# A change to a kernel

A Trainium2 kernel in raw Bass. Each change is traced through the code before it is run; then its result is given, and at the end why.

## The inputs

From the reference program:

~~~python
D_MODEL = 1024
BATCH = 1
SEQ = 256
DEPTH = 2
GRID_W = 64
CTX_LEN = 256
N_MIXERS = 2
N_A_LAYERS = (DEPTH + 1) // 2
N_B_LAYERS = DEPTH // 2
D_FF = 2816
N_MOD = 9
EPS = 1e-6
ROPE_BASE = 10000.0
Q_BLOCK = 128
NEG_INF = -1e30
A_HEADS = 8
A_HEAD_DIM = 64
A_V_DIM = 2 * A_HEAD_DIM
A_QKV_COLS = 3 * A_HEADS * A_V_DIM
A_WIDTH = A_HEADS * A_V_DIM
B_Q_HEADS = 16
B_KV_HEADS = 4
B_HEAD_DIM = 64
B_GROUP = B_Q_HEADS // B_KV_HEADS
B_QKV_COLS = (B_Q_HEADS + 2 * B_KV_HEADS) * B_HEAD_DIM
B_WIDTH = B_Q_HEADS * B_HEAD_DIM
WINDOW = 128
BAND_BLOCK = 128
DEPTH_2 = 1
N_HEADS_DIL = 6
N_HEADS_MOBA = 6
N_HEADS_MEM = 4
N_HEADS_MIX = N_HEADS_DIL + N_HEADS_MOBA + N_HEADS_MEM
HEAD_DIM = D_MODEL // N_HEADS_MIX
W_DIL = N_HEADS_DIL * HEAD_DIM
W_MOBA = N_HEADS_MOBA * HEAD_DIM
W_MEM = N_HEADS_MEM * HEAD_DIM
MIX_WIDTH = W_DIL + W_MOBA + W_MEM
IN_WIDTH = 3 * W_DIL + 3 * W_MOBA + W_MEM
DIL_CONFIGS = ((128, 1), (512, 4), (2048, 16))
MOBA_BLOCK = 256
MOBA_TOPK = 3
def setup_inputs(seed=0):
    out = dict(first_inputs(seed))
    for name, value in second_inputs(seed + 1).items():
        if name != "x":
            out[name + "_2"] = value
    return out
def setup_inputs(seed=0):
    import zlib
    import numpy as np
    out = dict(_drawn_inputs(seed))
    spreads = {}
    factors = {'a_q_gain': 2.822,
     'a_k_gain': 2.705,
     'b_q_gain': 7.103,
     'b_k_gain': 7.031,
     'b_sink': 8.0,
     'qg_dil_2': 5.651,
     'kg_dil_2': 5.344,
     'qg_moba_2': 5.583,
     'kg_moba_2': 5.316,
     'qg_mem_2': 4.609,
     'kg_mem_2': 4.853,
     'g_memtok_2': 3.481,
     'og_dil_2': 15.614,
     'og_moba_2': 15.169,
     'og_mem_2': 20.372,
     'g_ffn_2': 11.875}
    for name, (base, spread) in spreads.items():
        noise = np.random.default_rng([zlib.crc32(name.encode()), seed]).standard_normal(out[name].shape)
        drawn = base * np.exp(spread * noise) if base else spread * noise
        out[name] = jnp.asarray(drawn.astype(out[name].dtype))
    for name, factor in factors.items():
        out[name] = (out[name] * factor).astype(out[name].dtype)
    return out
~~~

## The kernel

This version passes the check below. Parts that the changes do not touch are left out, as marked.

~~~python
from contextlib import ExitStack
import concourse.bass as bass
from concourse import mybir
F32 = mybir.dt.float32
F32R = mybir.dt.float32r
U32 = mybir.dt.uint32
ACT = mybir.ActivationFunctionType
ALU = mybir.AluOpType
AX_X = mybir.AxisListType.X
P = 128
D = 1024
KC = D // P
NT = 256
HALVES = 2
FC = 22
WO_T = 3
R = 4
AHEAD = 3
HEAD = 64
EPS = 1e-6
NEG = -1.0e30
SCALE = HEAD ** -0.5
# ... lines 23 to 30 stand in the diff
TOKENS_PER_GROUP = 4
SMALL = {}
_at = 0
for _name, _n in (("a_q", 1), ("a_k", 1), ("a_sub", 1), ("b_q", 1), ("b_k", 1), ("dil_q", 1), ("dil_k", 1),
                  ("moba_q", 1), ("moba_k", 1), ("mem_q", 1), ("mem_k", 1), ("g_mix", KC), ("g_mem", KC),
                  ("og", KC), ("g_ffn", KC), ("one", 1), ("sink", 16), ("lam", 4 * HEAD), ("c", 2 * KC),
                  ("ada_b", 2 * ADA_CHUNKS)):
    SMALL[_name] = (_at, _n)
    _at += _n
# ... lines 40 to 55 stand in the diff
        def sem(name):
            return ctx.enter_context(nc.semaphore(name))
        KB = 1024
        base = 1152
        raw = sb("raw", [P, R, D], base)
        w_hi = sb("w_hi", [P, R, D], base + 16 * KB, F32R)
        w_lo = sb("w_lo", [P, R, D], base + 32 * KB, F32R)
        X = sb("X", [P, HALVES, KC, NT], base + 48 * KB)
        H = sb("H", [P, HALVES, 2, KC, NT], base + 64 * KB, F32R)
        gates_at = base + 80 * KB
        arena = base + 96 * KB
# ... lines 67 to 73 stand in the diff
        Qc = sb("Qc", [P, KC, NT], arena)
        Kc = sb("Kc", [P, KC, NT], arena + 8 * KB)
# ... lines 76 to 83 stand in the diff
        S = sb("S", [P, 2, PEER_ROWS, P], arena + 8 * KB)
        cand = sb("cand", [P, 2, 8, 256], arena + 24 * KB)
        match = sb("match", [P, 8, TOPK, TOPK], arena + 40 * KB)
# ... lines 87 to 99 left out
        stage_y = sb("stage_y", [P, 2, 512], scratch + 12 * KB)
        stage_z = sb("stage_z", [P, 2, 512], scratch + 16 * KB)
        consts = sb("consts", [P, 4, P], scratch + 20 * KB)
# ... lines 103 to 111 stand in the diff
        idx_T = sb("idx_T", [P, 3, NT], peer_at)
        iota = sb("iota", [P, P], peer_at + 3 * KB)
        spread1 = sb("spread1", [P, 2, TOKENS_PER_GROUP, P], peer_at + 4 * KB)
# ... lines 115 to 117 left out
        pw_hi = sb("pw_hi", [P, 2, NT], peer_at + 4 * KB, F32R)
        pw_lo = sb("pw_lo", [P, 2, NT], peer_at + 6 * KB, F32R)
# ... lines 120 to 130 stand in the diff
        raw_loaded = [sem(f"raw_loaded{s}") for s in range(R)]
        hi_ready = sem("hi_ready")
        lo_ready = sem("lo_ready")
        tile_used = sem("tile_used")
        x_done = sem("x_done")
        sq_ready = sem("sq_ready")
        sq_used = sem("sq_used")
        x_sq_ready = sem("x_sq_ready")
        x_sums_ready = sem("x_sums_ready")
        mem_sums = sem("mem_sums")
        mem_sq = sem("mem_sq")
        rs_ready = sem("rs_ready")
        mem_root = sem("mem_root")
        z_ready = sem("z_ready")
        y_ready = sem("y_ready")
        hh_ready = sem("hh_ready")
        hl_ready = sem("hl_ready")
        silu_done = sem("silu_done")
        a_ready = sem("a_ready")
        act_hi_ready = sem("act_hi_ready")
        act_lo_ready = sem("act_lo_ready")
        dve_chain = sem("dve_chain")
        act_chain = sem("act_chain")
        table_loaded = sem("table_loaded")
        const_made = sem("const_made")
        lam_ready = sem("lam_ready")
        out_stored = sem("out_stored")
        stage_sems = {}
        def of(stage, name):
            key = f"{stage}_{name}"
            if key not in stage_sems:
                stage_sems[key] = sem(key)
            return stage_sems[key]
        def sm(name, c=0, n=1):
            at = SMALL[name][0] + c
            return small[:, at:at + n]
# ... lines 167 to 183 left out
        for name, halves, groups, src, (scale, shift), summed in (
                ("pre0", "LC", whole, x_src("LC"), modulated(0, 0, 1), False),
                ("mix_a", "LC", whole, x_src("LC"), modulated(0, 3, 4), True),
                ("sub_a", "LC", [([c], P) for c in range(KC)], lambda c: Q[:, c, :].rearrange("p (a n) -> p a n", a=2),
                 gain("a_sub", False), False),
                ("post0", "LC", whole, x_src("LC"), modulated(0, 6, 7), True),
# ... lines 190 to 219 left out
        PROJ = {
            "qkv_a": tile_list(("n", 8, "LC", "a_q", True, "Q"), ("n", 8, "LC", "a_k", True, "K"),
                               ("v", 8, "LC", None, False, "V")),
            "qkv_b": tile_list(("n", 2, "LC", "b_k", True, "K2"), ("v", 2, "LC", None, False, "V"),
                               ("n", 8, "L", "b_q", True, "Q")),
# ... lines 225 to 231 left out
        PAIRS = {
            "pair_a": dict(proj="qkv_a", units=[(p, q) for p in range(KC) for q in range(4)], per=4),
# ... lines 234 to 239 stand in the diff
            return (0, 512) if pair == "pair_b" else (0, NT)
        def proj_bank(k):
            return bank[(1, 6, 7)[k % 3]]
        block = ctx.enter_context(nc.Block())
        @block.sync
        def _(sp):
# ... lines 246 to 283 stand in the diff
                sp.wait_ge(of("peer", "out_ready"), c + 1)
                sp.dma_start(out[:, c, :], X[:, 0, c, :]).then_inc(out_stored, 16)
            sp.wait_ge(out_stored, 16 * KC)
        @block.scalar
        def _(act):
            chain = [0]
            def link(ins):
                chain[0] += 1
                ins.then_inc(act_chain, 1)
                act.wait_ge(act_chain, chain[0])
            def split(t, i=0, per=0):
                if isinstance(i, int):
                    t, per = t + per * i, 0
                    if t >= N_TILES:
                        return
                s = t % R
                act.wait_ge(raw_loaded[s], 16 * (t // R + 1) + 16 * (per // R) * i)
                if t >= R or per:
                    act.wait_ge(tile_used, t - R + 1 + per * i)
                nc.scalar.activation(w_hi[:, s, :], raw[:, s, :], ACT.Copy).then_inc(hi_ready, 1)
            def norm(name):
                n = NORMS[name]
                hv = n["halves"]
                def high(c):
                    act.wait_ge(z_ready, n["chunk_at"] + c + 1)
# ... lines 309 to 316 left out
                def root(g):
                    if g >= 2:
                        act.wait_ge(z_ready, n["chunk_at"] + n["groups"][g - 2][0][-1] + 1)
# ... lines 320 to 325 left out
                else:
                    at = 0
# ... lines 328 to 347 left out
            def squares(update, halves, i, q):
                act.wait_ge(x_done, KC * update + q + 1 + 4 * i)
                src = X[:, :, 4 * i + q, :] if halves == "LC" else X[:, 0, 4 * i + q, :]
# ... lines 351 to 375 left out
            def project(stage):
# ... lines 377 to 387 left out
                for k, t in enumerate(tiles):
                    w = width(t["halves"])
                    split(t0 + k + AHEAD)
                    act.wait_ge(tile_used, t0 + k + 1)
# ... lines 392 to 408 left out
            def attend(pair):
                plan = PAIRS[pair]
                units, per = plan["units"], plan["per"]
                diff = pair == "pair_a"
                def exps(u):
                    p, q = units[u]
# ... lines 415 to 430 stand in the diff
                    p, q = units[u]
                    lo, hi = unit_keys(pair, q)
                    act.wait_ge(of(pair, "tr_ready"), u + 1)
                    if p >= 2:
                        act.wait_ge(of(pair, "pv_ready"), p - 1)
                    if diff:
                        to = pT[:, p % 2, :].rearrange("p (k q) -> p k q", k=4)[:, lo // P:hi // P, q * P:(q + 1) * P]
                        ins = nc.scalar.activation(to, bank[4][:, 0:hi - lo].rearrange("p (k q) -> p k q", q=P),
                                                   ACT.Copy)
                    else:
                        nk = hi // P
                        for c in range(2):
                            to = pT[:, p % 2, c * D:c * D + nk * NT].rearrange("p (k q) -> p k q", k=nk)[
                                :, :, q * P:(q + 1) * P]
                            ins = nc.scalar.activation(to, bank[4 + c][:, 0:hi].rearrange("p (k q) -> p k q", q=P),
                                                       ACT.Copy)
                    ins.then_inc(of(pair, "pT_ready"), 1)
                def o_out(p):
                    act.wait_ge(of(pair, "pv_ready"), p + 1)
                    if pair == "pair_b":
                        nc.scalar.activation(H[:, 0, 0, p, :], bank[6 + p % 2][:, 0:NT], ACT.Copy
                                             ).then_inc(of(pair, "o_ready"), 1)
                    elif pair == "pair_a":
                        nc.scalar.activation(Q[:, p, :], bank[6 + p % 2][:, :], ACT.Copy
                                             ).then_inc(of(pair, "o_ready"), 1)
# ... lines 456 to 469 stand in the diff
                        split(FIRST[stage] + q + AHEAD, i, 4)
# ... lines 471 to 477 stand in the diff
            nc.scalar.activation(tiny[:, 4:6], tiny[:, 2:4], ACT.Exp).then_inc(lam_ready, 1)
            for c in range(KC):
                if c >= 2:
                    act.wait_ge(mem_sums, c - 1)
                nc.scalar.activation(stage_z[:, c % 2, 0:NT], mem[:, c, :], ACT.Square, scale=D ** -0.5
                                     ).then_inc(mem_sq, 1)
# ... lines 484 to 489 stand in the diff
            act.dma_start(rope[:, :, :], rope_in).then_inc(table_loaded, 16)
            norm("mix_a")
# ... lines 492 to 500 left out
            act.dma_start(rope[:, :, :], rope_in).then_inc(table_loaded, 16)
            act.dma_start(mask[:, :, :], mask_in).then_inc(table_loaded, 16)
# ... lines 503 to 507 left out
            nc.scalar.activation(H[:, 1, 0, :, :], mem[:, :, :], ACT.Copy).then_inc(mem_split, 1)
            ffn(3, "L", 5)
            act.wait_ge(x_done, 6 * KC)
            act.dma_start(bias[:, :, :, :], bias_in).then_inc(table_loaded, 16)
# ... lines 512 to 518 left out
            act.dma_start(sub[:, :, :], sub_in).then_inc(table_loaded, 16)
# ... lines 520 to 522 left out
            nc.scalar.activation(best_v[:, :, :, :], best_v[:, :, :, :], ACT.Exp).then_inc(of("peer", "exp_ready"), 1)
            for n in range(3):
                act.wait_ge(of("peer", "idx_tr"), n + 1)
                nc.scalar.activation(idx_T[:, n, :], bank[n][:, 0:NT], ACT.Copy).then_inc(of("peer", "idx_ready"), 1)
# ... lines 527 to 560 left out
        def _(dve):
            chain = [0]
            def link(ins):
                chain[0] += 1
                ins.then_inc(dve_chain, 1)
                dve.wait_ge(dve_chain, chain[0])
            def split(t, i=0, per=0):
                if isinstance(i, int):
                    t, per = t + per * i, 0
                    if t >= N_TILES:
                        return
                s = t % R
                dve.wait_ge(hi_ready, t + 1 + per * i)
                nc.vector.tensor_tensor(w_lo[:, s, :], raw[:, s, :], w_hi[:, s, :].bitcast(F32), ALU.subtract
                                        ).then_inc(lo_ready, 1)
            def norm(name):
# ... lines 577 to 579 left out
                def low(c):
                    dve.wait_ge(hh_ready, n["chunk_at"] + c + 1)
                    y = z_buf(c)
                    if n["shift"] is not None:
                        dve.wait_ge(y_ready, n["shifted_at"] + c + 1)
                        y = stage_y[:, c % 2, :]
                    nc.vector.tensor_tensor(h_ap(1, c, hv), cols(y, hv), h_ap(0, c, hv).bitcast(F32), ALU.subtract
                                            ).then_inc(hl_ready, 1)
# ... lines 588 to 595 left out
                            ins = nc.vector.scalar_tensor_tensor(out=cols(z_buf(c), hv), in0=n["src"](c),
                                                                 scalar=n["scale"](c, 0), in1=cols(rs, hv),
                                                                 op0=ALU.mult, op1=ALU.mult)
                        else:
                            ins = nc.vector.tensor_tensor(cols(z_buf(c), hv), n["src"](c), cols(rs, hv), ALU.mult)
# ... lines 601 to 637 left out
            def project(stage):
                tiles = PROJ[stage]
                t0 = FIRST[stage]
                def dest(t):
                    to, c, w = t["to"], t["c"], width(t["halves"])
# ... lines 643 to 646 left out
                def scaled(k):
# ... lines 648 to 654 left out
                    to = stage_y[:, y % 2, 0:w] if t["rope"] else dest(t)
                    nc.vector.scalar_tensor_tensor(out=to, in0=stage_raw[:, k % 2, 0:w], scalar=sm(t["gain"]), in1=rs,
                                                   op0=ALU.mult, op1=ALU.mult).then_inc(of(stage, "y_ready"), 1)
                def second(k):
# ... lines 659 to 664 left out
                    src = bank[4 + z % 2][:, 0:w]
                    if t["kind"] == "v":
                        c = t["c"] + (int(t["to"][1]) if stage == "proj_c" else 0)
                        to = (Vc if stage == "proj_c" else V)[:, 0:w // P, c * P:(c + 1) * P]
# ... lines 669 to 695 left out
            def attend(pair):
                plan = PAIRS[pair]
                units, per = plan["units"], plan["per"]
                diff = pair == "pair_a"
                def maxima(u):
# ... lines 701 to 708 left out
                    for c in range(2):
                        src = bank[2 * b + c][:, 0:n]
                        if diff:
                            ins = nc.vector.tensor_reduce(top[:, c:c + 1], src, AX_X, ALU.max)
                        else:
                            head = 2 * p + c
                            if pair == "pair_b":
                                add, least = mask[:, q, :], sm("sink", head)
                            else:
                                add = bias[:, head, q, :] if head < 12 else zeros[:, 0:NT]
# ... lines 719 to 725 left out
                                            ALU.mult).then_inc(of(pair, "max_ready"), 1)
                def weigh(u):
# ... lines 728 to 749 stand in the diff
                    dve.wait_ge(of(pair, "o_ready"), p + 1)
                    nc.vector.tensor_tensor(H[:, 0, 1, p, :], bank[6 + p % 2][:, 0:NT], H[:, 0, 0, p, :].bitcast(F32),
                                            ALU.subtract).then_inc(of(pair, "ol_ready"), 1)
                if diff:
                    dve.wait_ge(lam_ready, 2)
                    link(nc.vector.tensor_tensor(tiny[:, 6:7], tiny[:, 5:6], tiny[:, 4:5], ALU.subtract))
# ... lines 756 to 770 stand in the diff
                        m = 4 * i + q
                        split(FIRST[stage] + q + AHEAD, i, 4)
                        dve.wait_ge(tile_used, FIRST[stage] + q + 1 + 4 * i)
# ... lines 774 to 779 left out
            nc.vector.memset(tiny[:, 0:1], EPS).then_inc(const_made, 1)
# ... lines 781 to 790 left out
            link(nc.vector.reciprocal(stage_rs[:, 1, 0:NT], stage_rs[:, 1, 0:NT]))
            for c in range(KC):
# ... lines 793 to 809 stand in the diff
                    ins = nc.vector.tensor_scalar(part, part, 1.0, None, ALU.add)
                for which in halved:
# ... lines 812 to 818 stand in the diff
            ffn(0, 0, 2, "LC")
            norm("mix_a")
# ... lines 821 to 835 stand in the diff
            project_out("out_a", 0, "LC")
            norm("post0")
            ffn(1, 0, 8, "LC")
            norm("pre1")
            ffn(2, 1, 2, "LC")
            norm("mix_b")
# ... lines 842 to 847 stand in the diff
            nc.vector.tensor_tensor(H[:, 1, 1, :, :], mem[:, :, :], H[:, 1, 0, :, :].bitcast(F32), ALU.subtract
                                    ).then_inc(mem_split, 1)
# ... lines 850 to 853 left out
            dve.wait_ge(of("pair_c", "o_ready"), KC)
# ... lines 855 to 868 left out
            dve.wait_ge(of("peer_q", "z_ready"), PEER_ROWS)
# ... lines 870 to 954 left out
            dve.wait_ge(tile_used, N_TILES)
            for c in range(KC):
                nc.vector.tensor_tensor(X[:, 0, c, :], X[:, 0, c, :], bank[c // 2][:, (c % 2) * NT:(c % 2 + 1) * NT],
                                        ALU.add).then_inc(of("peer", "out_ready"), 1)
        @block.gpsimd
        def _(pool):
            def norm(name):
                n = NORMS[name]
                for c in range(KC):
                    pool.wait_ge(z_ready, n["chunk_at"] + c + 1)
# ... lines 965 to 974 left out
            pool.wait_ge(of("peer_q", "z_ready"), PEER_ROWS)
# ... lines 976 to 978 left out
        def _(pe):
# ... lines 980 to 984 left out
            def product(to, t, halves, i=0, per=0):
                pe.wait_ge(lo_ready, t + 1 + per * i)
                for k in range(KC):
# ... lines 988 to 993 stand in the diff
                at = n["own_at"]
                for g, (chunks, _) in enumerate(n["groups"]):
                    for c in chunks:
                        pe.wait_ge(sq_ready, at + 1)
                        ins = nc.tensor.matmul(bank[g][:, 0:w], ones, stage_sq[:, (at - n["own_at"]) % 2, 0:w],
                                               start=c == chunks[0], stop=c == chunks[-1])
                        ins.then_inc(sq_used, 1)
                        at += 1
            def open_x_sums():
                nc.tensor.matmul(bank[0][:, :], zeros[:, 0:P], zeros[:, :], start=True, stop=False, skip_group_check=True)
            def x_sum(update, halves, i, q, last=False):
                w = width(halves)
                pe.wait_ge(x_sq_ready, KC * update + q + 1 + 4 * i)
                return nc.tensor.matmul(bank[0][:, 0:w], ones, sq_buf(q, i)[:, 0:w], start=False, stop=last,
                                        skip_group_check=True)
# ... lines 1009 to 1011 left out
            def first_products(name, targets, t0, halves):
                pe.wait_ge(lo_ready, t0 + len(targets))
                w = width(halves)
                for k in range(KC):
                    pe.wait_ge(hl_ready, NORMS[name]["chunk_at"] + k + 1)
                    for n, to in enumerate(targets):
                        ins = passes(to[:, 0:w], (t0 + n) % R, k, h_ap(0, k, halves), h_ap(1, k, halves), k == 0,
                                     k == KC - 1)
                        if k == KC - 1:
                            ins.then_inc(tile_used, 1)
            def ffn(f, name, halves, update):
# ... lines 1023 to 1029 left out
                pe.wait_ge(a_ready, FC * f + FC - 1)
# ... lines 1031 to 1045 left out
            def project(stage, name=None):
# ... lines 1047 to 1050 left out
                for k in range(len(tiles) + 2):
# ... lines 1052 to 1074 left out
                    to = bank[4 + z % 2]
# ... lines 1076 to 1092 left out
            def attend(pair):
                plan = PAIRS[pair]
                units, per, stage = plan["units"], plan["per"], plan["proj"]
                diff = pair == "pair_a"
# ... lines 1097 to 1099 left out
                pe.wait_ge(of(stage, "z_ready"), last["z"])
                q_of = Qc if pair == "pair_c" else Q
                def scores(u):
                    p, q = units[u]
                    lo, hi = unit_keys(pair, q)
                    if u >= 2:
                        pe.wait_ge(of(pair, "p_ready" if diff else "max_ready"), u - 1)
# ... lines 1107 to 1113 left out
                def transposes(u):
                    p, q = units[u]
                    lo, hi = unit_keys(pair, q)
                    pe.wait_ge(of(pair, "w_ready"), u + 1)
                    if u >= 1:
                        pe.wait_ge(of(pair, "pT_ready"), u)
# ... lines 1120 to 1126 stand in the diff
                    if p >= 2:
                        pe.wait_ge(of(pair, "ol_ready" if pair == "pair_b" else "o_ready"), p - 1)
                    to = bank[6 + p % 2]
                    if diff:
                        t = pT[:, p % 2, :].rearrange("p (k q) -> p k q", k=4)
                        for half, first in ((0, 0), (1, 2)):
                            for k in range(first, 4):
                                ins = nc.tensor.matmul(to[:, half * NT:(half + 1) * NT], V[:, k, p * P:(p + 1) * P],
                                                       t[:, k, half * NT:(half + 1) * NT], start=k == first, stop=k == 3)
                    else:
                        nk = 4 if pair == "pair_b" else 2
                        for c in range(2):
                            t = pT[:, p % 2, c * D:c * D + nk * NT].rearrange("p (k q) -> p k q", k=nk)
                            for k in range(nk):
                                at = (p // 2) * HEAD if pair == "pair_b" else (2 * p + c) * HEAD
                                v = (V if pair == "pair_b" else Vc)[:, k, at:at + HEAD]
# ... lines 1143 to 1158 stand in the diff
                    for q in range(4):
                        product(bank[4 + q], FIRST[stage] + q, halves, i, 4)
# ... lines 1161 to 1163 left out
            pe.wait_ge(in_loaded, 64)
            for c in range(KC):
# ... lines 1166 to 1194 stand in the diff
            pe.wait_ge(mod_ready, 2)
            sums("sub_a")
# ... lines 1197 to 1202 left out
            pe.wait_ge(of("pair_b", "ol_ready"), KC)
# ... lines 1204 to 1213 left out
            for n in range(3):
                for t in range(2):
                    src = sel[:, n, t, :] if n < 2 else gate_tok[:, t, :]
# ... lines 1217 to 1237 left out
            def down(t, c, b, i=0, per=0):
# ... lines 1239 to 1243 left out
                ins.then_inc(tile_used, 1)
# ... lines 1245 to 1254 left out
def kernel(**inputs):
# ... lines 1256 to 1260 left out
    def blocks(w):
        n = w.shape[1] // P
        return w.reshape(KC, P, n, P).transpose(2, 1, 0, 3).reshape(n, P, D)
    def ffn_in(w):
        n = w.shape[1] // 2
        return np.stack([blocks(w[:, :n]), blocks(w[:, n:])], 1).reshape(-1, P, D)
    def ffn_out(w):
        full = np.zeros((WO_T * D, D), f32)
        full[:FC * P] = w
        return full.reshape(WO_T, KC, P, KC, P).transpose(3, 0, 2, 1, 4).reshape(-1, P, D)
    def heads(w, *cuts):
        return blocks(np.concatenate([w[:, lo:hi] for lo, hi in cuts], 1))
    up = a["peer_u_2"][0].reshape(EXPERT_CHUNKS, P, KC, P).transpose(0, 3, 2, 1).reshape(-1, P, D)
    down = a["peer_v_2"][0].reshape(EXPERT_CHUNKS, P, D)
    experts = [up[0], up[1]]
    for c in range(2, EXPERT_CHUNKS):
# ... lines 1277 to 1291 stand in the diff
        return v.reshape(-1, P).T
    def row(v):
# ... lines 1294 to 1296 left out
    small = dict(
# ... lines 1298 to 1304 left out
    small = np.concatenate([small[k] for k in SMALL], 1)
# ... lines 1306 to 1327 left out
    for h in range(6):
        bias[h] = np.where(count > 0, (np.log(np.maximum(count, 1)) - slopes[2 * h] * dist) / SCALE, NEG)
        bias[6 + h] = np.where(dist >= 0, -slopes[2 * h + 1] * dist / SCALE, NEG)
# ... lines 1331 to 1337 stand in the diff
    args = {}
    for name in arrays:
# ... lines 1340 to 1346 left out
~~~

## The check

Each version is built for the chip and then run in the instruction-level simulator with its race detector on. The run must end, and the outputs must be finite and agree with the reference within bounds. A version can fail by a data race, a semaphore race, a deadlock, NaN or inf, wrong values, a read of memory that it has not written, or a refusal by the build. The simulator fills memory that was never written with NaN and refuses most reads of bytes that still belong to an earlier tile.

## Change 1, to the kernel above

~~~diff
--- before.py
+++ after.py
@@ -23,8 +23,7 @@
 LAM_INIT = 0.2
 N_MOD = 9
 ADA_CHUNKS = N_MOD * KC
-ADA_PER = 2
-ADA_EARLY = 5 * KC
+ADA_PART = (5 * KC, 9 * KC, 4 * KC)
 EXPERT_CHUNKS = 128
 TOPK = 16
 PEER_ROWS = 16
@@ -40,16 +39,17 @@
 N_SMALL = _at
 def stream_plan():
     at, first = 0, {}
-    for name, n in (("wi0", 2 * FC), ("wo0", KC * WO_T), ("qkv_a", 24), ("out_a", KC),
+    for name, n in (("ada0", ADA_PART[0]), ("wi0", 2 * FC), ("wo0", KC * WO_T), ("qkv_a", 24),
+                    ("ada1", ADA_PART[1]), ("out_a", KC),
                     ("wi1", 2 * FC), ("wo1", KC * WO_T), ("wi2", 2 * FC), ("wo2", KC * WO_T),
-                    ("qkv_b", 12), ("out_b", KC), ("wi3", 2 * FC), ("wo3", KC * WO_T),
+                    ("qkv_b", 12), ("ada2", ADA_PART[2]), ("out_b", KC), ("wi3", 2 * FC), ("wo3", KC * WO_T),
                     ("proj_c", 24), ("out_c", KC), ("peer_q", PEER_ROWS), ("peer", 2 * EXPERT_CHUNKS)):
         assert at % R == 0 and n % R == 0
         first[name] = at
         at += n
     return first, at
 FIRST, N_TILES = stream_plan()
-def program(nc, w_stream, w_ada, x_in, mem_in, small_in, const_in, rope_in, mask_in, bias_in, sub_in, out):
+def program(nc, w_stream, x_in, mem_in, small_in, const_in, rope_in, mask_in, bias_in, sub_in, out):
     with ExitStack() as ctx:
         def sb(name, shape, at, dt=F32):
             return nc.alloc_sbuf_tensor_at(name, shape, dt, offset=at)
@@ -67,7 +67,6 @@
         scratch = arena + 88 * KB
         act_hi = sb("act_hi", [P, FC, 2 * NT], arena, F32R)
         act_lo = sb("act_lo", [P, FC, 2 * NT], arena + 44 * KB, F32R)
-        ada_w = sb("ada_w", [P, R, ADA_PER, D], arena)
         Q = sb("Q", [P, KC, 2 * NT], arena)
         K = sb("K", [P, KC, 2 * NT], arena + 16 * KB)
         V = sb("V", [P, 4, D], arena + 32 * KB)
@@ -76,8 +75,8 @@
         Vc = sb("Vc", [P, 2, D], arena + 16 * KB)
         bias = sb("bias", [P, 12, 2, NT], arena + 24 * KB)
         pT = sb("pT", [P, 2, 2 * D], arena + 48 * KB)
-        probs = sb("probs", [P, 2, 2, 512], arena + 64 * KB)
-        logits = sb("logits", [P, 2, 2, 512], arena + 72 * KB)
+        probs = sb("probs", [P, 3, 2, 512], arena + 64 * KB)
+        logits = sb("logits", [P, 2, 2, 512], scratch)
         rope = sb("rope", [P, 2, 512], arena + 80 * KB)
         mask = sb("mask", [P, 2, 512], arena + 84 * KB)
         sub = sb("sub", [P, PEER_ROWS, P], arena)
@@ -103,9 +102,9 @@
         ident, ones, ones_head, rot = (consts[:, n, :] for n in range(4))
         small = sb("small", [P, N_SMALL], scratch + 22 * KB)
         mod = sb("mod", [P, 2, ADA_CHUNKS, 2], scratch + 24 * KB + 512)
-        cs = sb("cs", [P, 2 * KC], scratch + 25 * KB + 768)
+        cs = sb("cs", [P, KC, 2], scratch + 25 * KB + 768)
+        cs_split = sb("cs_split", [P, KC, 4], scratch + 25 * KB + 832, F32R)
         tiny = sb("tiny", [P, 64], scratch + 26 * KB)
-        ada_late = sb("ada_late", [P, R, D], scratch)
         mem = sb("mem", [P, KC, NT], scratch + 27 * KB)
         G = sb("G", [P, P, NT], gates_at)
         peer_at = gates_at + 128 * KB
@@ -120,11 +119,7 @@
         zeros = sb("zeros", [P, 512], peer_at + 12 * KB)
         bank = [ctx.enter_context(nc.psum_tensor(f"bank{n}", [P, 512], F32)) for n in range(8)]
         in_loaded = sem("in_loaded")
-        ada_loaded = [sem(f"ada_loaded{s}") for s in range(R)]
-        ada_used = sem("ada_used")
         mod_early = sem("mod_early")
-        late_loaded = [sem(f"late_loaded{s}") for s in range(R)]
-        late_used = sem("late_used")
         cs_ready = sem("cs_ready")
         mod_ready = sem("mod_ready")
         mem_split = sem("mem_split")
@@ -234,6 +229,16 @@
             "pair_b": dict(proj="qkv_b", units=[(p, q) for p in range(KC) for q in range(2)], per=2),
             "pair_c": dict(proj="proj_c", units=[(p, q) for p in range(KC) for q in range(2)], per=2),
         }
+        LAG = 2
+        def ada_at(pair, u):
+            part = {"pair_a": 1, "pair_b": 2}.get(pair)
+            if part is None:
+                return []
+            steps = len(PAIRS[pair]["units"])
+            n = ADA_PART[part]
+            return [FIRST[f"ada{part}"] + j for j in range(n * u // steps, n * (u + 1) // steps)]
+        def ada_out(part):
+            return bank[5][:, 0:4 * ADA_PART[1]] if part == 1 else bank[7][:, NT:NT + 4 * ADA_PART[2]]
         def unit_keys(pair, q):
             if pair == "pair_a":
                 return (0, 512) if q < 2 else (NT, 512)
@@ -246,38 +251,14 @@
             for to, src in ((small[:, :], small_in), (consts[:, :, :], const_in), (X[:, :, :, :], x_in),
                             (mem[:, :, :], mem_in)):
                 sp.dma_start(to, src).then_inc(in_loaded, 16)
-            def load_ada(i, s, first):
-                if not first:
-                    sp.wait_ge(ada_used, R * i + s - R + 1)
-                sp.dma_start(ada_w[:, s, :, :], w_ada[bass.ds(ADA_PER * (R * i + s), ADA_PER)].rearrange(
-                    "o p n -> p o n")).then_inc(ada_loaded[s], 16)
-            def load_late(i, s, first):
-                if not first:
-                    sp.wait_ge(late_used, R * i + s - R + 1)
-                sp.dma_start(ada_late[:, s, :], w_ada[bass.ds(ADA_EARLY + R * i + s, 1)].rearrange("o p n -> p (o n)")
-                             ).then_inc(late_loaded[s], 16)
             def load_tile(i, s, first):
                 if not first:
                     sp.wait_ge(lo_ready, R * i + s - R + 1)
                 sp.dma_start(raw[:, s, :], w_stream[bass.ds(R * i + s, 1)].rearrange("o p n -> p (o n)")
                              ).then_inc(raw_loaded[s], 16)
             for s in range(R):
-                load_ada(0, s, True)
-            for s in range(R):
                 load_tile(0, s, True)
-            with sp.Fori(1, ADA_EARLY // ADA_PER // R) as i:
-                for s in range(R):
-                    load_ada(i, s, False)
-            with sp.Fori(1, FIRST["out_a"] // R + 1) as i:
-                for s in range(R):
-                    load_tile(i, s, False)
-            sp.wait_ge(of("qkv_a", "z_ready"), PROJ["qkv_a"][-1]["z"])
-            for s in range(R):
-                load_late(0, s, True)
-            with sp.Fori(1, (2 * ADA_CHUNKS - ADA_EARLY) // R) as i:
-                for s in range(R):
-                    load_late(i, s, False)
-            with sp.Fori(FIRST["out_a"] // R + 1, N_TILES // R) as i:
+            with sp.Fori(1, N_TILES // R) as i:
                 for s in range(R):
                     load_tile(i, s, False)
             for c in range(KC):
@@ -415,16 +396,16 @@
                     lo, hi = unit_keys(pair, q)
                     n = hi - lo
                     act.wait_ge(of(pair, "max_ready"), u + 1)
-                    if u >= 2:
-                        act.wait_ge(of(pair, "tr_ready"), u - 1)
+                    if u >= 3:
+                        act.wait_ge(of(pair, "tr_ready"), u - 2)
                     for c in range(2):
                         src = bank[2 * (u % 2) + c][:, 0:n] if diff else logits[:, u % 2, c, 0:n]
-                        ins = nc.scalar.activation(probs[:, u % 2, c, 0:n], src, ACT.Exp,
+                        ins = nc.scalar.activation(probs[:, u % 3, c, 0:n], src, ACT.Exp,
                                                    bias=tiny[:, 16 + 2 * (u % 2) + c:17 + 2 * (u % 2) + c],
                                                    scale=SCALE if diff else 1.0,
-                                                   accum_out=tiny[:, 20 + 2 * (u % 2) + c:21 + 2 * (u % 2) + c])
+                                                   accum_out=tiny[:, 20 + 2 * (u % 3) + c:21 + 2 * (u % 3) + c])
                     if pair == "pair_b":
-                        ins = nc.scalar.activation(tiny[:, 24 + 2 * (u % 2):26 + 2 * (u % 2)],
+                        ins = nc.scalar.activation(tiny[:, 36 + 2 * (u % 3):38 + 2 * (u % 3)],
                                                    tiny[:, 28 + 2 * (u % 2):30 + 2 * (u % 2)], ACT.Exp)
                     ins.then_inc(of(pair, "p_ready"), 1)
                 def copies(u):
@@ -456,14 +437,15 @@
                     else:
                         nc.scalar.activation(Qc[:, p, :], bank[6 + p % 2][:, 0:NT], ACT.Copy
                                              ).then_inc(of(pair, "o_ready"), 1)
-                for u in range(len(units) + 1):
+                for u in range(len(units) + LAG + 1):
                     if u < len(units):
                         exps(u)
-                    if u >= 1:
-                        copies(u - 1)
-                        if u % per == 1 and u > per or (per == 1 and u > 1):
-                            o_out((u - 1) // per - 1)
-                o_out(len(units) // per - 1)
+                        for t in ada_at(pair, u):
+                            split(t + AHEAD)
+                    if LAG <= u < len(units) + LAG:
+                        copies(u - LAG)
+                    if u > LAG and (u - LAG) % per == 0:
+                        o_out((u - LAG) // per - 1)
             def project_out(stage, halves, update):
                 with act.Fori(0, 2) as i:
                     for q in range(4):
@@ -471,7 +453,10 @@
                         squares(update, halves, i, q)
             act.wait_ge(in_loaded, 64)
             act.wait_ge(const_made, 1)
-            nc.scalar.activation(cs[:, :], sm("c", 0, 2 * KC), ACT.Silu).then_inc(cs_ready, 1)
+            nc.scalar.activation(cs[:, :, :], sm("c", 0, 2 * KC).rearrange("p (k v) -> p k v", v=2), ACT.Silu
+                                 ).then_inc(cs_ready, 1)
+            act.wait_ge(cs_ready, 1)
+            nc.scalar.activation(cs_split[:, :, 0:2], cs[:, :, :], ACT.Copy).then_inc(cs_ready, 1)
             for t in range(AHEAD):
                 split(t)
             act.wait_ge(lam_ready, 1)
@@ -484,6 +469,9 @@
             act.wait_ge(mem_sums, KC)
             nc.scalar.activation(stage_rs[:, 1, 0:NT], bank[1][:, 0:NT], ACT.Sqrt, bias=tiny[:, 0:1]
                                  ).then_inc(mem_root, 1)
+            with act.Fori(0, ADA_PART[0] // R) as i:
+                for s in range(R):
+                    split(s + AHEAD, i, R)
             norm("pre0")
             ffn(0, "LC", 0)
             act.wait_ge(x_done, KC)
@@ -728,22 +716,22 @@
                     p, q = units[u]
                     lo, hi = unit_keys(pair, q)
                     n = hi - lo
-                    b = u % 2
-                    den = tiny[:, 20 + 2 * b:22 + 2 * b]
+                    r = u % 3
+                    den = tiny[:, 20 + 2 * r:22 + 2 * r]
                     dve.wait_ge(of(pair, "p_ready"), u + 1)
                     if pair == "pair_b":
-                        link(nc.vector.tensor_tensor(den, den, tiny[:, 24 + 2 * b:26 + 2 * b], ALU.add))
+                        link(nc.vector.tensor_tensor(den, den, tiny[:, 36 + 2 * r:38 + 2 * r], ALU.add))
                     link(nc.vector.reciprocal(den, den))
                     if diff:
                         link(nc.vector.tensor_tensor(den[:, 1:2], den[:, 1:2], tiny[:, 6:7], ALU.mult))
-                        link(nc.vector.tensor_scalar(probs[:, b, 0, 0:n], probs[:, b, 0, 0:n], den[:, 0:1], None,
+                        link(nc.vector.tensor_scalar(probs[:, r, 0, 0:n], probs[:, r, 0, 0:n], den[:, 0:1], None,
                                                      ALU.mult))
-                        ins = nc.vector.scalar_tensor_tensor(out=probs[:, b, 0, 0:n], in0=probs[:, b, 1, 0:n],
-                                                             scalar=den[:, 1:2], in1=probs[:, b, 0, 0:n],
+                        ins = nc.vector.scalar_tensor_tensor(out=probs[:, r, 0, 0:n], in0=probs[:, r, 1, 0:n],
+                                                             scalar=den[:, 1:2], in1=probs[:, r, 0, 0:n],
                                                              op0=ALU.mult, op1=ALU.add)
                     else:
                         for c in range(2):
-                            ins = nc.vector.tensor_scalar(probs[:, b, c, 0:n], probs[:, b, c, 0:n], den[:, c:c + 1],
+                            ins = nc.vector.tensor_scalar(probs[:, r, c, 0:n], probs[:, r, c, 0:n], den[:, c:c + 1],
                                                           None, ALU.mult)
                     ins.then_inc(of(pair, "w_ready"), 1)
                 def low(p):
@@ -756,15 +744,16 @@
                     link(nc.vector.tensor_scalar(tiny[:, 6:7], tiny[:, 6:7], -LAM_INIT, None, ALU.add))
                 if not diff:
                     dve.wait_ge(table_loaded, {"pair_b": 48, "pair_c": 64}[pair])
-                for u in range(len(units) + 1):
+                for u in range(len(units) + LAG + 2):
                     if u < len(units):
                         maxima(u)
-                    if u >= 1:
+                    if 1 <= u <= len(units):
                         weigh(u - 1)
-                    if pair == "pair_b" and u >= 2 * per and u % per == 0:
-                        low(u // per - 2)
-                if pair == "pair_b":
-                    low(KC - 1)
+                    if u < len(units):
+                        for t in ada_at(pair, u):
+                            split(t + AHEAD)
+                    if pair == "pair_b" and u > LAG + 1 and (u - LAG - 1) % per == 0:
+                        low((u - LAG - 1) // per - 1)
             def project_out(stage, gate, halves):
                 with dve.Fori(0, 2) as i:
                     for q in range(4):
@@ -793,17 +782,32 @@
                 ins = nc.vector.scalar_tensor_tensor(out=mem[:, c, :], in0=mem[:, c, :], scalar=sm("g_mem", c),
                                                      in1=stage_rs[:, 1, 0:NT], op0=ALU.mult, op1=ALU.mult)
             ins.then_inc(mem_split, 1)
+            dve.wait_ge(cs_ready, 2)
+            nc.vector.tensor_tensor(cs_split[:, :, 2:4], cs[:, :, :], cs_split[:, :, 0:2].bitcast(F32), ALU.subtract
+                                    ).then_inc(cs_ready, 1)
             flat = mod[:, :, :, :].rearrange("p l j v -> p (l j) v")
-            with dve.Fori(0, ADA_EARLY // ADA_PER // R) as i:
+            def early(i, s, first):
+                split(s + AHEAD, i, R)
+                dve.wait_ge(tile_used, s + 1 + R * i)
+                at = R * i + s
+                to = flat[:, bass.ds(at, 1), :].rearrange("p o v -> p (o v)") if not first else flat[:, s, :]
+                b = small[:, bass.ds(at + SMALL["ada_b"][0], 1)] if not first else sm("ada_b", s)
+                nc.vector.tensor_scalar(to, bank[4 + s][:, 0:2], b, None, ALU.add).then_inc(mod_early, 1)
+                dve.wait_ge(mod_early, 2 * at + 1)
+                nc.vector.tensor_tensor(to, to, bank[4 + s][:, 2:4], ALU.add).then_inc(mod_early, 1)
+            for s in range(R):
+                early(0, s, True)
+            with dve.Fori(1, ADA_PART[0] // R) as i:
                 for s in range(R):
-                    at = ADA_PER * (R * i + s)
-                    dve.wait_ge(ada_used, R * i + s + 1)
-                    for v in range(2):
-                        ins = nc.vector.tensor_tensor(
-                            flat[:, bass.ds(at, ADA_PER), v],
-                            bank[4 + s][:, 0:2 * ADA_PER].rearrange("p (j v) -> p j v", v=2)[:, :, v],
-                            small[:, bass.ds(at + SMALL["ada_b"][0], ADA_PER)], ALU.add)
-                    ins.then_inc(mod_early, 1)
+                    early(i, s, False)
+            def mods_of(part):
+                at, n = sum(ADA_PART[:part]), ADA_PART[part]
+                dve.wait_ge(tile_used, FIRST[f"ada{part}"] + n)
+                src = ada_out(part).rearrange("p (j v) -> p j v", v=4)
+                to = flat[:, at:at + n, :]
+                bias_of = sm("ada_b", at, n)[:, :, None].to_broadcast([P, n, 2])
+                link(nc.vector.tensor_tensor(to, src[:, :, 0:2], bias_of, ALU.add))
+                link(nc.vector.tensor_tensor(to, to, src[:, :, 2:4], ALU.add))
             def adjust(layer, ones_more, halved):
                 for which in ones_more:
                     part = mod[:, layer, which * KC:(which + 1) * KC, :]
@@ -812,7 +816,7 @@
                     part = mod[:, layer, which * KC:(which + 1) * KC, :]
                     ins = nc.vector.tensor_scalar(part, part, 0.5, None, ALU.mult)
                 return ins
-            dve.wait_ge(mod_early, ADA_EARLY // ADA_PER // 1)
+            dve.wait_ge(mod_early, 2 * ADA_PART[0])
             adjust(0, (1, 4), (2,)).then_inc(mod_ready, 1)
             dve.wait_ge(mod_ready, 1)
             norm("pre0")
@@ -821,15 +825,9 @@
             dve.wait_ge(table_loaded, 16)
             project("qkv_a")
             attend("pair_a")
-            dve.wait_ge(late_used, 2 * ADA_CHUNKS - ADA_EARLY)
-            for v in range(2):
-                ins = nc.vector.tensor_tensor(
-                    flat[:, ADA_EARLY:, v],
-                    bank[5][:, 0:2 * (2 * ADA_CHUNKS - ADA_EARLY)].rearrange("p (j v) -> p j v", v=2)[:, :, v],
-                    sm("ada_b", ADA_EARLY, 2 * ADA_CHUNKS - ADA_EARLY), ALU.add)
-            link(ins)
+            mods_of(1)
             adjust(0, (7,), (8,))
-            adjust(1, (1, 4, 7), (2, 8)).then_inc(mod_ready, 1)
+            adjust(1, (1, 4), (2,)).then_inc(mod_ready, 1)
             dve.wait_ge(mod_ready, 2)
             dve.wait_ge(of("pair_a", "o_ready"), KC)
             norm("sub_a")
@@ -842,6 +840,9 @@
             dve.wait_ge(table_loaded, 48)
             project("qkv_b")
             attend("pair_b")
+            mods_of(2)
+            adjust(1, (7,), (8,)).then_inc(mod_ready, 1)
+            dve.wait_ge(mod_ready, 3)
             project_out("out_b", 1, "L")
             norm("post1")
             dve.wait_ge(mem_split, 2)
@@ -988,6 +989,14 @@
                     ins = passes(to[:, 0:width(halves)], t % R, k, h_ap(0, k, halves), h_ap(1, k, halves),
                                  k == 0, k == KC - 1)
                 ins.then_inc(tile_used, 1)
+            def conditioned(to, t, i=0, per=0):
+                pe.wait_ge(lo_ready, t + 1 + per * i)
+                for k in range(KC):
+                    for part in (w_hi, w_lo):
+                        ins = nc.tensor.matmul(to, part[:, t % R, k * P:(k + 1) * P], cs_split[:, k, :],
+                                               start=k == 0 and part is w_hi, stop=k == KC - 1 and part is w_lo,
+                                               skip_group_check=True)
+                ins.then_inc(tile_used, 1)
             def sums(name):
                 n = NORMS[name]
                 w = width(n["halves"])
@@ -1120,7 +1129,7 @@
                     for c in range(1 if diff else 2):
                         for b in range((hi - lo) // P):
                             ins = nc.tensor.transpose(bank[4 + c][:, b * P:(b + 1) * P],
-                                                      probs[:, u % 2, c, b * P:(b + 1) * P], ident)
+                                                      probs[:, u % 3, c, b * P:(b + 1) * P], ident)
                     ins.then_inc(of(pair, "tr_ready"), 1)
                 def values(p):
                     pe.wait_ge(of(pair, "pT_ready"), per * (p + 1))
@@ -1143,16 +1152,17 @@
                                 ins = nc.tensor.matmul(to[HEAD * c:HEAD * (c + 1), 0:NT], v, t[:, k, :], start=k == 0,
                                                        stop=k == nk - 1)
                     ins.then_inc(of(pair, "pv_ready"), 1)
-                lates = 2 * ADA_CHUNKS - ADA_EARLY if diff else 0
-                for u in range(len(units) + 1):
+                for u in range(len(units) + LAG + 1):
                     if u < len(units):
                         scores(u)
-                    for n in range(lates * u // (len(units) + 1), lates * (u + 1) // (len(units) + 1)):
-                        late(n)
-                    if u >= 1:
-                        transposes(u - 1)
-                        if u % per == 0:
-                            values(u // per - 1)
+                        for t in ada_at(pair, u):
+                            part = 1 if diff else 2
+                            j = 4 * (t - FIRST[f"ada{part}"])
+                            conditioned(ada_out(part)[:, j:j + 4], t)
+                    if u > LAG and (u - LAG) % per == 0:
+                        values((u - LAG) // per - 1)
+                    if LAG <= u < len(units) + LAG:
+                        transposes(u - LAG)
             def project_out(stage, halves, update):
                 open_x_sums()
                 with pe.Fori(0, 2) as i:
@@ -1166,29 +1176,17 @@
                 pe.wait_ge(mem_sq, c + 1)
                 nc.tensor.matmul(bank[1][:, 0:NT], ones, stage_z[:, c % 2, 0:NT], start=c == 0, stop=c == KC - 1
                                  ).then_inc(mem_sums, 1)
-            sums("pre0")
-            pe.wait_ge(cs_ready, 1)
-            cond = cs[:, :].rearrange("p (k v) -> p k v", v=2)
+            pe.wait_ge(cs_ready, 3)
             def early(i, s, first):
-                pe.wait_ge(ada_loaded[s], 16 * i + 16)
                 if not first:
-                    pe.wait_ge(mod_early, R * i + s - R + 1)
-                for j in range(ADA_PER):
-                    for k in range(KC):
-                        ins = nc.tensor.matmul(bank[4 + s][:, 2 * j:2 * j + 2], ada_w[:, s, j, k * P:(k + 1) * P],
-                                               cond[:, k, :], start=k == 0, stop=k == KC - 1)
-                ins.then_inc(ada_used, 1)
-            def late(n):
-                pe.wait_ge(late_loaded[n % R], 16 * (n // R) + 16)
-                for k in range(KC):
-                    ins = nc.tensor.matmul(bank[5][:, 2 * n:2 * n + 2], ada_late[:, n % R, k * P:(k + 1) * P],
-                                           cond[:, k, :], start=k == 0, stop=k == KC - 1)
-                ins.then_inc(late_used, 1)
+                    pe.wait_ge(mod_early, 2 * (R * i + s - R + 1))
+                conditioned(bank[4 + s][:, 0:4], s, i, R)
             for s in range(R):
                 early(0, s, True)
-            with pe.Fori(1, ADA_EARLY // ADA_PER // R) as i:
+            with pe.Fori(1, ADA_PART[0] // R) as i:
                 for s in range(R):
                     early(i, s, False)
+            sums("pre0")
             ffn(0, "pre0", "LC", 0)
             project("qkv_a", "mix_a")
             attend("pair_a")
@@ -1277,15 +1275,16 @@
         experts += [up[c], down[c - 2]]
     experts += [down[-2], down[-1]]
     pre_i, pre_o, post_i, post_o = (a[k] for k in ("ffn_pre_wi", "ffn_pre_wo", "ffn_post_wi", "ffn_post_wo"))
+    ada = np.concatenate([blocks(a["ada_w"][n]) for n in range(2)])
+    ada = np.split(ada, np.cumsum(ADA_PART)[:-1])
     w_stream = np.concatenate([
-        ffn_in(pre_i[0]), ffn_out(pre_o[0]), blocks(a["a_w_qkv"][0]), blocks(a["a_w_o"][0]),
+        ada[0], ffn_in(pre_i[0]), ffn_out(pre_o[0]), blocks(a["a_w_qkv"][0]), ada[1], blocks(a["a_w_o"][0]),
         ffn_in(post_i[0]), ffn_out(post_o[0]), ffn_in(pre_i[1]), ffn_out(pre_o[1]),
-        heads(a["b_w_qkv"][0], (1024, 1536), (0, 1024)), blocks(a["b_w_o"][0]),
+        heads(a["b_w_qkv"][0], (1024, 1536), (0, 1024)), ada[2], blocks(a["b_w_o"][0]),
         ffn_in(post_i[1]), ffn_out(post_o[1]),
         blocks(a["w_mem_kv_2"][0]), blocks(a["w_in_2"][0]), blocks(a["w_out_2"][0]),
         blocks(a["w_peer_q_2"][0]), np.stack(experts)])
     assert w_stream.shape[0] == N_TILES
-    w_ada = np.concatenate([blocks(a["ada_w"][n]) for n in range(2)])
     def tokens(x):
         return x.T.reshape(KC, P, -1).transpose(1, 0, 2)
     def col(v):
@@ -1331,7 +1330,7 @@
     bias = bias.astype(f32).reshape(12, 2, P, NT).transpose(2, 0, 1, 3)
     subs = np.stack([a["peer_subkeys_1_2"][0], a["peer_subkeys_2_2"][0]], 1).reshape(PEER_ROWS, P, P).transpose(2, 0, 1)
     arrays = dict(
-        w_stream=w_stream, w_ada=w_ada, x_in=np.stack([tokens(a["x"][0]), tokens(a["ctx"][0])], 1),
+        w_stream=w_stream, x_in=np.stack([tokens(a["x"][0]), tokens(a["ctx"][0])], 1),
         mem_in=tokens(a["mem_2"][0]), small_in=small, const_in=consts, rope_in=rope, mask_in=mask, bias_in=bias,
         sub_in=subs)
     nc = bacc.Bacc("TRN2", target_bir_lowering=False, num_devices=1, dynamic_dma_scratch_size=1024)
~~~

### Trace

1. Hunks in order.
   - `ADA_PART = (40, 72, 32)` replaces `ADA_EARLY`.
   - `stream_plan` gains `ada0`, `ada1` and `ada2`; `w_ada` goes.
   - `ada_w` and `ada_late` go. `probs` grows to 3 slots, `logits` moves to `scratch`, and `cs` and `cs_split` are new.
   - The ada semaphores go.
   - `LAG`, `ada_at` and `ada_out` (bank 5, or bank 7 upper half) are new.
   - SP becomes one tile loop.
   - ACT: `exps` uses mod 3, the loop lags by 2, and ada splits and the `cs_split` copy are added.
   - DVE: `weigh` uses mod 3; `early` and `mods_of` are new.
   - PE: `conditioned` is new, the attend loop is lagged, and `sums("pre0")` moves after `early`.
   - Host: weights are merged into one stream.

2. Bytes. `probs` is 3·2·512·4 = 12 KiB at arena+64..76 KiB; the old `logits` held 72..80 and `rope` starts at 80. `mod` ends at scratch+25 KiB+640, `cs` takes 768..832 and `cs_split` 832..960, and `tiny` starts at 26 KiB. `N_SMALL` is 476 words, 1904 bytes, below the 2.5 KiB before `mod`. These fit.

3. `logits` at scratch+0..8 KiB. Which stage buffers live there is left out. PE enters attend only after `pe.wait_ge(of(stage, "z_ready"), last["z"])`, and `maxima` needs the scores, so PE's staging reads precede it. Nothing printed contradicts the move.

4. Tile stream. 40, 72 and 32 are multiples of R=4 and sum to 144 = 2·72. ACT splits tiles 0..2 up front. The `Fori` of 10 trips splits s+3+4i, that is 3..42; `ffn(0)` continues at 40+3 = 43. At t=3, i=0 the wait is `tile_used >= 0`; for tile 4 (s=1, i=0) it is 1, so tile 0 is consumed before its slot is rewritten. SP's reload waits `lo_ready` at R·i+s-R+1. Consistent.

5. `cs_split`. ACT writes `cs` (`cs_ready` 1), waits 1, writes columns 0:2 (2). DVE waits 2, writes 2:4 (3). PE waits 3. Every column is written before use, and each increment is ordered after the last. Does PE waiting for 3 block ACT? The memory sums PE owes come before that wait, so no. The product of (w_hi, w_lo) with the four columns gives W·c_hi in 0:2 and W·c_lo in 2:4; DVE adds both and the bias. Correct arithmetic.

6. `early`. For tile n, DVE raises `mod_early` to 2n+1, waits for it, then to 2n+2. PE at tile n≥4 waits 2(n-4+1), which is exactly the second read of tile n-4 from the same bank. At the last tile, n=39, the wait is 72. The final `dve.wait_ge(mod_early, 80)` matches 2·40. `sums("pre0")` follows on PE while ACT's `norm("pre0")` follows its split loop; neither precedes what it needs. The PSUM groups are closed before the next start, so clearing a bank's bits loses no open sum.

7. Attention lag, pair_a (32 units, 72 tiles, 2 or 3 per step). Can it deadlock? PE at u needs tile t, split three tiles earlier and hence at step u-1 or before. ACT's split of t+3 waits for tile t-1, which PE reaches after `scores(u)` and before `transposes(u-2)`. `exps(u)` waits `tr_ready` u-2, that is `transposes(u-3)`, issued at PE step u-1. `values(p)` at u=4p+6 waits `pT_ready` 4p+4, met by ACT at step 4p+5. Last trip: u=34 gives p=7 for both `values` and `o_out`. No cycle.

8. Slots mod 3. `exps(u)` rewrites `probs[u%3]` and `tiny[20+2(u%3)]` after `transposes(u-3)`, which itself waited `w_ready` u-2, so `weigh(u-3)` has finished. The sink terms move to 36..41 because den slot 2 now takes 24:26. The max pair 16..19 remains mod 2: DVE's `weigh(u-2)` wait on `p_ready` u-1 precedes `maxima(u)`. Closed.

9. Bank 5 in pair_a. Pair_a's `copies` reads only bank 4, scores use 0..3, values 6 and 7. `mods_of(1)` waits `tile_used` for all 72 and PE waits `mod_ready` 2 before `sums("sub_a")`. 288 columns fit. Closed.

10. Bank 7 in pair_b: `bank[7][:, NT:NT + 128]`. The same bank's columns 0..255 hold `values(p)` for odd p, read by ACT in `o_out(p)` (`bank[6 + p % 2][:, 0:NT]`) and by DVE in `low(p)`. Is `conditioned` ordered against those reads? 16 units and 32 tiles give 2 tiles per step.
   - PE step 6 ends with `values(1)` into bank 7, raising `pv_ready` to 2, then `transposes(4)`.
   - ACT step 6: `exps(6)`, splits of tiles 15 and 16, `copies(4)`, then `o_out(1)`, reading bank 7.
   - PE step 7: `scores(7)` waits `max_ready` 6, which comes from `maxima(5)`. `conditioned` for tile 14 waits `lo_ready` for tile 14, split at step 5; tile 15 was split at ACT step 6, before `o_out(1)`.
   So no printed wait makes the writes of tiles 14 and 15 to bank 7 follow `o_out(1)`.

11. The DVE reader. `low(1)` runs at DVE step 7, after the splits of tiles 17 and 18. ACT's split of 18 needs tile 14 used but not tile 15. PE's tile 15, then tiles 16 and 17 at step 8 (whose splits were issued at DVE step 6 and earlier in step 7), have no wait on `ol_ready` 2. PE's only `ol_ready` wait in the loop is inside `values(3)`, at step 10. So `low(1)` is also unordered with the writes of tiles 15 to 17. The same repeats for p=3 and 5.

12. Do disjoint columns make this safe? The Trainium skill's PSUM page says TensorE writing and ScalarE or VectorE reading one bank and 32-partition quadrant at once raises `PSUM_COLLISION`, even at disjoint columns. The accesses here span all 128 partitions, so every quadrant is shared. Byte ranges never overlap, so finite values would be right if only bytes were compared.

13. After the loop. Does PE's out_b product into `bank[7]` (q=3) overtake `mods_of(2)`? It waits `lo_ready` for tile out_b+3, while attend's splits reach only out_b+2; that split is issued by DVE after `mods_of(2)`. Ordered.

14. Modulation use. Part 1 covers layer 0 indices 5..8 and layer 1 indices 0..4; part 2 covers layer 1 indices 5..8, completed before `project_out("out_b", ...)`. `adjust` halves and increments match that division. The [P, n, 2] broadcast bias is a stride-0 SBUF operand, with one PSUM input per instruction. Legal.

15. Weighing. Streams, semaphores, slots and arithmetic close. The one fault is bank 7 in pair_b: PE writes the upper half with nothing ordering them against ACT's and DVE's reads of the lower half. Whether it shows depends on bank-level checking or on overlap in time, so it is possible rather than certain. The forecast is a PSUM bank conflict.

Verdict before the run: it fails with a data race (chance of passing: 42 in 100).

### Result

The version failed with a data race.

~~~text
PsumBankConflict: PSUM bank conflict (core 0): Activation READ(bank7) and the earlier PE WRITE(bank7) both use PSUM bank 7, partitions 0-31, and nothing orders them: the earlier instruction is PE instruction #8272 and engine Activation is only synchronized with PE instructions through #8254.
Prior Instruction I-12679 :  PE Matmult out=[dt.float32@bank7_set+312:[[512, 128], [1, 4]]] in=[dt.float32r@cs_split_91_set+28:[[32, 128], [1, 4]], dt.float32r@w_lo_51_set+2944:[[4096, 128], [1, 128]]] start_tensor_calc=False stop_tensor_calc=True tile_size=(128, 128) tile_position=(0, 0)  update:S[tile_used]++1
Current Instruction I-2069 : ACT Activation wait:S[pair_b_pv_ready]>=2 out=[dt.float32r@H_53_set+256:[[8192, 128], [1, 256]]] in=[dt.float32@bank7_set:[[512, 128], [1, 256]], 0, 1, 0] func=ActivationFunctionType.Copy  update:S[pair_b_o_ready]++1
~~~

## Trying a fix

Step 10 found this: `bank7_set+312` is column 256 + 4·14, so PE #8272 closes ada2 tile 14, while `pair_b_pv_ready>=2` is `o_out(1)`; Activation is synchronized only through PE #8254. All banks are busy, so `values` must stay in bank 6, behind `low(p - 1)`, leaving bank 7 to `conditioned`.

~~~diff
--- before.py
+++ after.py
@@ -430,5 +430,5 @@
                     act.wait_ge(of(pair, "pv_ready"), p + 1)
                     if pair == "pair_b":
-                        nc.scalar.activation(H[:, 0, 0, p, :], bank[6 + p % 2][:, 0:NT], ACT.Copy
+                        nc.scalar.activation(H[:, 0, 0, p, :], bank[6][:, 0:NT], ACT.Copy
                                              ).then_inc(of(pair, "o_ready"), 1)
                     elif pair == "pair_a":
@@ -737,5 +737,5 @@
                 def low(p):
                     dve.wait_ge(of(pair, "o_ready"), p + 1)
-                    nc.vector.tensor_tensor(H[:, 0, 1, p, :], bank[6 + p % 2][:, 0:NT], H[:, 0, 0, p, :].bitcast(F32),
+                    nc.vector.tensor_tensor(H[:, 0, 1, p, :], bank[6][:, 0:NT], H[:, 0, 0, p, :].bitcast(F32),
                                             ALU.subtract).then_inc(of(pair, "ol_ready"), 1)
                 if diff:
@@ -1134,7 +1134,10 @@
                 def values(p):
                     pe.wait_ge(of(pair, "pT_ready"), per * (p + 1))
-                    if p >= 2:
-                        pe.wait_ge(of(pair, "ol_ready" if pair == "pair_b" else "o_ready"), p - 1)
-                    to = bank[6 + p % 2]
+                    if pair == "pair_b":
+                        if p >= 1:
+                            pe.wait_ge(of(pair, "ol_ready"), p)
+                    elif p >= 2:
+                        pe.wait_ge(of(pair, "o_ready"), p - 1)
+                    to = bank[6 if pair == "pair_b" else 6 + p % 2]
                     if diff:
                         t = pT[:, p % 2, :].rearrange("p (k q) -> p k q", k=4)
~~~

Bank 7 then has no ACT or DVE reader in the loop, and `mods_of(2)` reads it after all ada2 tiles. In bank 6, `values(p)` follows `low(p - 1)`, which follows `o_out(p - 1)`. The new risk is deadlock: `values(p)` stands at PE step 2p+4, while `low(p - 1)` at DVE step 2p+3 needs PE only through step 2p+3, so no cycle appears. A later fault hidden by this one, such as one around `logits` in `scratch`, remains possible. Chance of passing: 85 in 100.

The patched version passed the check.

The run confirms the patched order in the simulator; the patched version was not run on a chip. It cures the fault, keeping the tile stream and the lag but giving up alternate value banks: `values(p)` now waits for `low(p - 1)`, not `low(p - 2)`. In the try, "must stay in bank 6" is false: `conditioned` could instead wait on `ol_ready`, with `low` moved ahead of DVE's splits in the same step.

## Why change 1 failed

The rule comes from the message and the Trainium skill's PSUM page: accesses by two engines to one bank and partition group must be ordered, whatever the columns. In the kernel before the change the late sums used bank 5 during pair_a, so bank 7 held only values in pair_b. A run on a chip could go wrong too (not run): that page measures `PSUM_COLLISION` and wrong reads for overlapping TensorE writes and ScalarE reads, even at disjoint columns.

The trace in hindsight. Steps 10 and 12 decided it: step 10 reached the very pair, tile 14 against `o_out(1)`, and step 12 gave the bank rule.

Step 11 is false in "PE's only `ol_ready` wait in the loop is inside `values(3)`": every `values(p)` with p at least 2 waits, so `values(2)` at step 8 waits for 1; only the first wait for 2 stands in `values(3)`. Its range "tiles 15 to 17" is short: tile 18, issued at step 9, was split at DVE step 7 before `low(1)`, so it is unordered with that read as well.

Step 1 is false in calling `cs` new: the kernel had it at the same offset, and the change only reshapes it. Step 3 rested on left-out lines. The result settles step 15's doubt about bank-level checking.

To carry over. When accumulation is placed in spare columns of a PSUM bank that another engine reads meanwhile, trace a wait from each such read to the next TensorE write of that bank, because disjoint columns do not separate them.
